# A change to a kernel

A Trainium2 kernel in raw Bass. Each change is traced through the code before it is run; then its result is given, and at the end why.

## The inputs

From the reference program:

~~~python
D_MODEL = 1024
BATCH = 1
SEQ = 256
DEPTH = 2
N_HEADS = 16
HEAD_DIM = D_MODEL // N_HEADS
ROPE_THETA = 10000.0
N_MIXERS = 2
DN_ALPHA = (2 * DEPTH) ** 0.25
DN_BETA = (8 * DEPTH) ** -0.25
LN_EPS = 1e-5
NEG = -1e30
FORCE = 1e9
NSA_KV_GROUPS = 4
NSA_HPG = N_HEADS // NSA_KV_GROUPS
NSA_KV_DIM = NSA_KV_GROUPS * HEAD_DIM
NSA_CMP_LEN = 32
NSA_CMP_STRIDE = 16
NSA_CMP_HIDDEN = 256
NSA_SEL_BLOCK = 64
NSA_SEL_TOPN = 16
NSA_WINDOW = 512
NSA_QB = 64
NSA_IN_DIM = D_MODEL + 6 * NSA_KV_DIM + 3 * N_HEADS
MOBA_BLOCK = 256
MOBA_TOPK = 3
MOBA_QB = 16
MOBA_IN_DIM = 3 * D_MODEL
N_EXPERTS = 16
N_GROUPS = 4
EXPERTS_PER_GROUP = N_EXPERTS // N_GROUPS
TOP_K = 2
D_EXPERT = 512
N_NSA_LAYERS = (DEPTH + 1) // 2
N_MOBA_LAYERS = DEPTH // 2
kernel_name = 'nsa_moba_interleaved_grouped_moe_deepnorm'
~~~

The reference program's inputs, by name, type and shape:

~~~text
x: float32 [1, 256, 1024]
nsa_w_in: float32 [1, 1024, 2608]
nsa_w_out: float32 [1, 1024, 1024]
nsa_cmp_k_w1: float32 [1, 2048, 256]
nsa_cmp_k_w2: float32 [1, 256, 64]
nsa_cmp_v_w1: float32 [1, 2048, 256]
nsa_cmp_v_w2: float32 [1, 256, 64]
nsa_cmp_k_pos: float32 [1, 32, 64]
nsa_cmp_v_pos: float32 [1, 32, 64]
moba_w_in: float32 [1, 1024, 3072]
moba_w_out: float32 [1, 1024, 1024]
router_w: float32 [1024, 16]
router_bias: float32 [16]
moe_w_gate: float32 [2, 16, 1024, 512]
moe_w_up: float32 [2, 16, 1024, 512]
moe_w_down: float32 [2, 16, 512, 1024]
ln_g: float32 [2, 2, 1024]
ln_b: float32 [2, 2, 1024]
~~~

## The kernel

This version passes the check below. Parts that the changes do not touch are left out, as marked.

~~~python
from collections import namedtuple
from contextlib import ExitStack
import numpy as np
import concourse.bass as bass
from concourse import mybir
F32 = mybir.dt.float32
F32R = mybir.dt.float32r
BF16 = mybir.dt.bfloat16
I32 = mybir.dt.int32
ALU = mybir.AluOpType
ACT = mybir.ActivationFunctionType
AX = mybir.AxisListType
P = 128
D, S = 1024, 256
T = S // P
KJ = D // P
H, DH = 16, 64
G, HPG = 4, 4
UNIT = 512
NEG = -1e30
ALPHA = 4.0 ** 0.25
EPS = 1e-5
CL, CS = 32, 16
NC = (S - CL) // CS + 1
CH = 256
E, EG = 16, 4
# ... lines 27 to 29 left out
SLOTS = 64
ROUNDS = S // SLOTS
WBUF = 3
SLOT = 8
DUOS = PAIRS // 2
CONST = {}
# ... lines 36 to 46 stand in the diff
        at, n = CONST[name]
        c[:a.shape[0], at:at + n] = a.reshape(a.shape[0], n)
    p = np.arange(P)
    put("ident", np.eye(P))
    put("alphai", np.eye(P) * ALPHA)
    put("causal", np.where(p[None, :] > p[:, None], NEG, 0.0))
# ... lines 53 to 56 left out
    def rope(pos):
        ang = pos.astype(f)[:, None] * inv[None, :]
        cos, sin = np.cos(ang), np.sin(ang)
        return np.concatenate([cos, cos], 1), np.concatenate([-sin, sin], 1)
    cos, sin = rope(np.arange(S))
    tiles = lambda a: a.reshape(T, P, -1).transpose(1, 0, 2)
    put("cosk", tiles(cos))
    put("sink", tiles(sin))
# ... lines 65 to 77 stand in the diff
    return c
def build(nc, x, consts, w_in0, w_out0, cmp_kw1, cmp_kw2, cmp_vw1, cmp_vw2, cmp_kpos, cmp_vpos,
          w_in1, w_out1, router_w, router_b, w_gate, w_up, w_down, ln_g, ln_b, out):
    ctx = ExitStack()
    with ctx:
        def sb(name, shape, dt=F32):
            return ctx.enter_context(nc.sbuf_tensor(name, shape, dt))
        def sem(name):
            return ctx.enter_context(nc.semaphore(name))
# ... lines 87 to 93 stand in the diff
        R2 = sb("R2", [P, T * D])
        R3 = sb("R3", [P, T * D])
# ... lines 96 to 106 stand in the diff
            at, n = CONST[name]
            return cst[:, at:at + n]
        ident = const("ident")
# ... lines 110 to 116 stand in the diff
        xTr = R3[:, :].rearrange("p (j t) -> p j t", j=KJ)
        Xp = [v[:, :, :].rearrange("p j t -> p (j t)").rearrange("p (a j c) -> p a j c", a=T, j=KJ) for v in (xh, xl)]
        XeT = [v[:, :].rearrange("p (j c) -> p j c", j=KJ) for v in (R2, R3)]
        Y = R6[:, 1024:1024 + D]
        stage = [R6[:, n * UNIT:(n + 1) * UNIT] for n in range(2)]
# ... lines 122 to 137 stand in the diff
        hid = R4[:, 0:FE]
        sg = R4[:, FE:2 * FE]
        hT = R4[:, 2 * FE:3 * FE].rearrange("p (k c) -> p k c", k=FJ)
# ... lines 141 to 143 left out
        gates = tiny(T * 3 * H).rearrange("p (a h) -> p a h", a=T)
        posT = tiny(2 * 16).rearrange("p (w m) -> p w m", w=2)
        sums = tiny(12).rearrange("p (b t a) -> p b t a", b=3, t=T)
        nmax = tiny(8).rearrange("p (b a h) -> p b a h", b=2, a=T)
        coef = tiny(12).rearrange("p (b t a) -> p b t a", b=3, t=T)
# ... lines 149 to 157 left out
        ch = tiny(T * E * EG)
        rank = tiny(T * E)
        sel2 = tiny(T * E)
        gs = tiny(T * EG)
        gsel = tiny(T * EG)
        sel = tiny(T * E).rearrange("p (a e) -> p a e", a=T)
# ... lines 164 to 169 stand in the diff
        cmpw_used = sem("cmpw_used")
        bconst = sem("bconst")
        out_done = sem("out_done")
        padded, round_over = sem("padded"), sem("round_over")
        dve_step, pool_step = sem("dve_step"), sem("pool_step")
        LS = namedtuple("LS", "xt xh xt_sb proj rope_mul roped copied tr tr_copied s_done mx exp coef scaled "
# ... lines 176 to 185 stand in the diff
            return 2 * (k * T + t) + w + 1
        RT = namedtuple("RT", "xt xt_sb logits score sel pos table over xp xl ln_in")
        R = RT(*(sem(f"route_{n}") for n in RT._fields))
        rbase = [RT(*[0] * len(RT._fields)), RT(4, 4, 1, 1, 1, 1, 1, 1, T, T, 32)]
        RD = namedtuple("RD", "gate_done up_done gathered onehot gp silu h xe gt gt_copied ht ht_sb y0 y y_d y_a comb")
        main = RD(*(sem(f"{n}_main") for n in RD._fields))
        XD = namedtuple("XD", "w " + " ".join(RD._fields) + " shift")
        spare = [XD(*(sem(f"{n}_more{l}") for n in XD._fields)) for l in range(2)]
# ... lines 194 to 209 left out
        def wait_consumed(eng, what):
# ... lines 211 to 216 left out
            elif n in OUT:
                l, w = divmod(OUT.index(n), 2)
                eng.wait_ge(L.mix, base[l].mix + 2 * w + 2)
            else:
                eng.wait_ge(w_lo, chunk(n, KJ - 1) + 1)
        GATES = 5 * KJ
        chunk = lambda u, j: u * KJ + j if u < 5 else GATES + 1 + (u - 7) * KJ + j
        def wait_buffer(eng, c):
# ... lines 225 to 227 left out
            if c == GATES:
                eng.wait_ge(L.proj, 11)
                return
            l, v, j = (0, c // KJ, c % KJ) if c < GATES else (1, (c - GATES - 1) // KJ, (c - GATES - 1) % KJ)
            if j == KJ - 1:
                eng.wait_ge(L.proj, base[l].proj + 2 * (v + 1))
            else:
                eng.wait_ge(w_used, (5 * l + v) * (KJ - 1) + j + 1)
        def ropes(l, n):
            return max(0, min(n + 1 - ROPE0[l], ROPED[l]))
# ... lines 238 to 246 stand in the diff
            def unit_src(u):
                if u < 5:
                    return w_in0[:, NSA_COLS[u]:NSA_COLS[u] + UNIT]
# ... lines 250 to 254 left out
            def slot_free(what):
                if AT[what] >= SLOT:
                    wait_consumed(sp, STREAM[AT[what] - SLOT])
# ... lines 258 to 276 left out
            def load_expert(n):
# ... lines 278 to 281 left out
                sp.dma_start(in_slot(what), expert_src(l, 2 * i + k % 2, k // 2)).then_inc(landing(what, 0)[0], 16)
            def load_ln(k, signal):
                l, s = k // 2, k % 2
                sp.dma_start(lnw[:, 0], ln_g[l, s:s + 1].to_broadcast([P, D])).then_inc(signal, 16)
                sp.dma_start(lnw[:, 1], ln_b[l, s:s + 1].to_broadcast([P, D])).then_inc(signal, 16)
            def spare_rounds(rd, l):
                with sp.Fori(0, ROUNDS - 1) as rho:
                    with sp.Fori(0, PAIRS) as i:
                        experts = [sp.snap(2 * i), sp.snap(2 * i + 1)]
                        sp.wait_ge(rd.gathered, sp.snap(2 * i + 2 * PAIRS * rho + 1))
                        for k in range(3):
                            for e in range(2):
                                sp.dma_start(ring[:, 2 * k + e], expert_src(l, experts[e], k)).then_inc(rd.w, 16)
                    sp.wait_ge(rd.comb, T * PAIRS * (rho + 1))
                    sp.sem_inc(round_over, 1)
# ... lines 297 to 304 stand in the diff
            sp.dma_start(wgt[:, :, :], w_in0[:, 2560:2608].rearrange("(j p) n -> p j n", p=P)).then_inc(s_in, 16)
            sp.dma_start(rw[:, :, :], router_w.rearrange("(j p) n -> p j n", p=P)).then_inc(s_in, 16)
            sp.dma_start(rb, router_b.to_broadcast([P, E])).then_inc(s_in, 16)
# ... lines 308 to 313 left out
            for l in range(2):
# ... lines 315 to 321 left out
                sp.wait_ge(L.pt, B.pt + len(ITEMS[l]))
# ... lines 323 to 325 left out
                sp.wait_ge(N.x_ready, ready(2 * l, T - 1, 1))
# ... lines 327 to 329 left out
                sp.wait_ge(R.over, C.over + 1)
                most = sp.value_load(over[0:1, 0:1], min_val=0, max_val=S)
                with sp.If(most > SLOTS):
                    sp.wait_ge(main.comb, T * PAIRS * (l + 1))
# ... lines 334 to 338 left out
        def bc(ap, axis, n):
            ap = ap.unsqueeze(axis)
            shape = list(ap.shape)
            shape[axis] = n
            return ap.to_broadcast(shape)
        V = [R4[:, 0:D].rearrange("p (a c) -> p a c", a=T), R4[:, :].rearrange("p (a c) -> p a c", a=T)]
        kT = R3[:, :].rearrange("p (j t) -> p j t", t=S)
        @block.tensor
        def _(pe):
            mm, tp = nc.tensor.matmul, nc.tensor.transpose
# ... lines 349 to 355 left out
            def project(l, i):
# ... lines 357 to 363 left out
                for j in range(KJ):
                    c = chunk(U0[l] + i, j)
                    pe.wait_ge(w_lo, c + 1)
                    for a in range(T):
                        to, tok = ps[:, (n + a) % 4, :], slice(a * P, (a + 1) * P)
# ... lines 369 to 371 left out
                        if j == KJ - 1:
                            last.then_inc(L.proj, 1)
                    if j < KJ - 1:
                        last.then_inc(w_used, 1)
            def transpose_roped(l, r):
                B = base[l]
                pe.wait_ge(L.roped, B.roped + r + 1)
                if r >= 2:
                    pe.wait_ge(L.tr_copied, B.tr_copied + r - 1)
                elif l == 0:
                    pe.wait_ge(stat_done, 4)
# ... lines 383 to 386 left out
                last.then_inc(L.tr, 1)
            def scores(l, m):
                B = base[l]
                jq, br, jk, _ = ITEMS[l][m]
                if m == 0:
                    pe.wait_ge(L.tr_copied, B.tr_copied + 8)
                    pe.wait_ge(L.copied, B.copied + copies(l, LAST[l] - 1))
                    pe.wait_ge(bconst, 3)
                if m >= 2:
                    pe.wait_ge(L.exp, B.exp + m - 1)
# ... lines 397 to 426 stand in the diff
                jq, br, _, cols = ITEMS[l][m]
                nb = BRANCHES[l]
                pe.wait_ge(L.pt_sb, B.pt_sb + 2 * m + 2)
# ... lines 430 to 461 stand in the diff
                B = base[l]
                for a in range(T):
                    if a:
                        pe.wait_ge(L.ot_sb, B.ot_sb + H // 2)
                    for w in range(2):
                        seed(a, w, False)
                for w, parts in ((0, ((0, 0), (0, 1), (1, 0), (1, 1))), (1, ((0, 0), (1, 0), (0, 1), (1, 1)))):
                    u = OUT[2 * l + w]
                    for n, (h, a) in enumerate(parts):
# ... lines 471 to 475 left out
                        if h:
                            last.then_inc(L.mix, 1)
# ... lines 478 to 480 left out
            def logits(l, a):
                pe.wait_ge(R.xt_sb, rbase[l].xt_sb + 2 * a + 2)
# ... lines 483 to 508 left out
            def from_hidden(rd, slots, order):
                for k, w in order:
                    for e in range(2):
                        at = (2 * k + w) * UNIT
# ... lines 513 to 583 left out
            for l in range(2):
                B, C = base[l], rbase[l]
                for a in range(T):
                    transpose_tile(a, L.xt, (lambda w: pe.wait_ge(x_in, 16)) if l == 0 else
                                   (lambda w: pe.wait_ge(N.x_ready, ready(1, a, w))))
                pe.wait_ge(L.xt_sb, B.xt_sb + 4)
                project(l, 0)
                project(l, 1)
                if l == 0:
                    pe.wait_ge(L.copied, B.copied + 2)
                    for w in range(2):
                        for g in range(G):
# ... lines 596 to 598 left out
                            if g % 2:
                                last.then_inc(kcvc_t, 1)
# ... lines 601 to 604 left out
                    for w in range(2):
                        for h in range(2):
                            pe.wait_ge(*landing(("cmp", w), h))
# ... lines 608 to 614 stand in the diff
                    transpose_roped(0, 3)
# ... lines 616 to 622 stand in the diff
                    pe.wait_ge(L.rope_mul, B.rope_mul + ropes(0, 6))
                    pe.wait_ge(w_lo, GATES + 1)
                    for a in range(T):
                        for j in range(KJ):
                            for k, (xs, ws) in enumerate(((xh, wh), (xh, wl), (xl, wh))):
                                cols = ws[:, GATES % WBUF, j * 3 * H:(j + 1) * 3 * H]
# ... lines 629 to 645 stand in the diff
                        transpose_roped(1, r + 1)
                        project(1, 2 + r // 2)
                attention(l)
                mix_out(l)
                transpose_tile(0, R.xt, lambda w: pe.wait_ge(N.x_ready, ready(2 * l, 0, w)))
# ... lines 651 to 653 left out
                transpose_tile(1, R.xt, lambda w: pe.wait_ge(N.x_ready, ready(2 * l, 1, w)))
# ... lines 655 to 662 left out
                mm(ps[0:1, 1, 2 * E:3 * E], ones[:, 0:1], sel[:, 1], start=False, stop=True).then_inc(R.pos, 1)
# ... lines 664 to 672 left out
        def _(act):
            copy = nc.scalar.copy
            def transposed(dst, a, signal, at, done):
                act.wait_ge(signal, at + 2 * a + 1)
# ... lines 677 to 731 left out
            for l in range(2):
                B, C = base[l], rbase[l]
                for n in range(4):
                    act.wait_ge(L.xt, B.xt + n + 1)
                    a, w = divmod(n, 2)
                    copy(xh[:, 4 * w:4 * w + 4, a * P:(a + 1) * P], ps[:, n, :].rearrange("p (j t) -> p j t", j=4)
                         ).then_inc(L.xh, 1)
                if l == 0:
                    for i in range(5):
                        for j in range(KJ):
                            split_hi(i, j)
                            if i == 1 and j in (1, 3):
                                n = j // 2
                                act.wait_ge(L.proj, B.proj + n + 1)
# ... lines 746 to 755 stand in the diff
                                act.wait_ge(L.rope_mul, n - 1)
                                c = 256 * (n // 2 - 1)
                                copy(V[0][:, n % 2, c:c + 256], ps[:, n % 4, 256:512]).then_inc(L.copied, 1)
                            if i in (3, 4) and j in (1, 2):
                                tr_copy(0, 2 * (i - 3) + j - 1)
                    wait_buffer(act, GATES)
                    act.wait_ge(s_in, 112)
                    copy(wh[:, GATES % WBUF, 0:KJ * 3 * H], wgt[:, :, :].rearrange("p j c -> p (j c)")).then_inc(w_hi, 1)
# ... lines 764 to 777 stand in the diff
                        copy(V[1][:, c % 2, (c // 2) * UNIT:(c // 2 + 1) * UNIT], ps[:, c % 4, :]).then_inc(L.copied, 1)
                    for i in range(6):
                        for j in range(KJ):
# ... lines 781 to 784 left out
                                values(j // 2 - 2)
                    values(2)
                    values(3)
# ... lines 788 to 813 stand in the diff
                for a in range(T):
                    transposed(xTr, a, R.xt, C.xt, R.xt_sb)
                    rows_hi(a)
# ... lines 817 to 828 left out
        def _(pool):
            tt = nc.gpsimd.tensor_tensor
            steps = [0]
            def step(ins):
                steps[0] += 1
                ins.then_inc(pool_step, 1)
                pool.wait_ge(pool_step, steps[0])
            def weigh(rd, e0, n):
                return tt(GP[:, :, 0:n], Pm[:, :, 0:n], bc(gate[:, :, e0], 3, SLOTS), ALU.mult).then_inc(rd.gp, 1)
            def experts(l):
                rd = main
                for g in range(DUOS):
# ... lines 841 to 843 left out
                        pool.wait_ge(rd.gt, 2 * n)
                    weigh(rd, slice(4 * g, 4 * g + 4), 4)
            def spare_round(rd, rho):
# ... lines 847 to 855 stand in the diff
                B, C = base[l], rbase[l]
                for r in range(8):
                    pool.wait_ge(L.rope_mul, B.rope_mul + r + 1)
                    n = 256 if l == 0 and r < 4 else UNIT
# ... lines 860 to 879 stand in the diff
                        tt(rstd[:, t:t + 1], ve[:, t:t + 1], half[:, t:t + 1], ALU.pow).then_inc(N.rstd, 1)
                    if k == 2 * l:
                        for a in range(T):
                            pool.wait_ge(R.xp, C.xp + a + 1)
                            tt(Xp[1][:, a], X[:, a].rearrange("p (c j) -> p j c", j=KJ), Xp[0][:, a], ALU.subtract
# ... lines 885 to 896 left out
        def _(dve):
            tt, ts, copy = nc.vector.tensor_tensor, nc.vector.tensor_scalar, nc.vector.tensor_copy
            stt = nc.vector.scalar_tensor_tensor
            steps = [0]
            def step(ins):
                steps[0] += 1
                ins.then_inc(dve_step, 1)
                dve.wait_ge(dve_step, steps[0])
            def transposed(dst, a, signal, at, done):
# ... lines 906 to 915 stand in the diff
                    dve.wait_ge(L.xh, base[l].xh + n + 1)
                    j, t = slice(4 * w, 4 * w + 4), slice(a * P, (a + 1) * P)
                    tt(xl[:, j, t], ps[:, n, :].rearrange("p (j t) -> p j t", j=4), xh[:, j, t], ALU.subtract).then_inc(L.xt_sb, 1)
            def split_lo(u, j):
                c = chunk(u, j)
                dve.wait_ge(w_hi, c + 1)
                tt(wl[:, c % WBUF], in_slot(("unit", u))[:, j * UNIT:(j + 1) * UNIT], wh[:, c % WBUF], ALU.subtract).then_inc(w_lo, 1)
            def windows(w, gp):
                dve.wait_ge(s_in, 112)
                dve.wait_ge(kcvc_t, 2 * w + gp + 1)
                for par in range(2):
                    h = slice(64 * par, 64 * par + 64)
# ... lines 928 to 934 stand in the diff
            def rope(l, r):
                B = base[l]
                n = ROPE0[l] + r
                dve.wait_ge(L.proj, B.proj + n + 1)
                if r >= 2:
                    dve.wait_ge(L.tr, B.tr + r - 1)
                a = n % 2
                isq = r >= 4 if l == 0 else r < 4
                nh = 4 if l == 0 and r < 4 else 8
                cos = const("cosq" if isq else "cosk")[:, a * DH:(a + 1) * DH]
                sin = const("sinq" if isq else "sink")[:, a * DH:(a + 1) * DH]
                src, to, to_b = ps[:, n % 4, 0:nh * DH], stage[r % 2][:, 0:nh * DH], rope_b[r % 2][:, 0:nh * DH]
                if l == 0 and nh == 8:
                    src = src.rearrange("p (a i c) -> p a i c", a=2, i=4)
                    to, to_b = (v.rearrange("p (i a c) -> p a i c", a=2, i=4) for v in (to, to_b))
                else:
                    src, to, to_b = (v.rearrange("p (h c) -> p h c", h=nh) for v in (src, to, to_b))
                rope_mul(src, to, to_b, cos, sin).then_inc(L.rope_mul, 1)
            def rope_mul(src, to, to_b, cos, sin):
# ... lines 954 to 957 left out
                tt(to, src, like(cos, DH), ALU.mult)
                tt(to_b[..., 0:32], src[..., 32:64], like(sin[:, 0:32], 32), ALU.mult)
                return tt(to_b[..., 32:64], src[..., 0:32], like(sin[:, 32:64], 32), ALU.mult)
            def attention_max(l, m):
# ... lines 962 to 976 stand in the diff
                dve.wait_ge(L.exp, B.exp + m + 1)
                if m >= 3:
                    dve.wait_ge(L.scaled, B.scaled + m - 2)
                c = coef[:, m % 3]
                last = nc.vector.reciprocal(c, sums[:, m % 3])
# ... lines 982 to 986 left out
                last.then_inc(L.coef, 1)
            def layer_norm(k, t, signal, counts, ln_in, ln_n):
# ... lines 989 to 993 left out
                ts(ve[:, t:t + 1], mv[:, t, 1:2], EPS, None, ALU.add).then_inc(N.stats, 1)
                dve.wait_ge(ln_in, ln_n)
                for w in range(2):
                    c = slice(w * UNIT, (w + 1) * UNIT)
                    last = stt(X[:, t, c], ps[:, 4 + 2 * t + w, :], mv[:, t, 0:1], lnw[:, 0, c], ALU.subtract, ALU.mult)
                    if w == 0:
                        first = steps[0] = steps[0] + 1
# ... lines 1001 to 1004 left out
                for w in range(2):
                    c = slice(w * UNIT, (w + 1) * UNIT)
                    dve.wait_ge(dve_step, first + w)
# ... lines 1008 to 1083 left out
            def spare_round(rd, rho):
                ts(pos, pos, float(-SLOTS), None, ALU.add).then_inc(rd.shift, 1)
# ... lines 1086 to 1098 left out
            for l in range(2):
                B, C = base[l], rbase[l]
                if l == 0:
                    for a in range(T):
                        split_x(0, a)
                    for i in range(5):
                        for j in range(KJ):
# ... lines 1106 to 1108 left out
                            if i >= 2 and j in (2, 5):
                                rope(0, 2 * (i - 2) + j // 5)
                            if i in (2, 3) and j in (3, 6):
                                windows(i - 2, j // 6)
                    dve.wait_ge(w_hi, GATES + 1)
                    tt(wl[:, GATES % WBUF, 0:KJ * 3 * H], wgt[:, :, :].rearrange("p j c -> p (j c)"),
                       wh[:, GATES % WBUF, 0:KJ * 3 * H], ALU.subtract).then_inc(w_lo, 1)
# ... lines 1116 to 1127 stand in the diff
                    step(last)
                else:
                    for i in range(6):
                        for j in range(KJ):
                            split_lo(7 + i, j)
                            if 1 <= i <= 4 and j in (2, 5):
                                rope(1, 2 * (i - 1) + j // 5)
                n, nb = len(ITEMS[l]), BRANCHES[l]
                for m in range(n + 4):
                    if m < n:
# ... lines 1138 to 1147 stand in the diff
                        copy(OT[jq], ps[:, 6 + jq % 2, 0:S]).then_inc(L.ot_sb, 1)
                for t in range(T):
                    layer_norm(2 * l, t, L.mix, [B.mix + t + 1, B.mix + t + 3], L.ln_in, B.ln_in + 32)
                    transposed(xTr, t, R.xt, C.xt, R.xt_sb)
# ... lines 1152 to 1191 left out
~~~

## The check

Each version is built for the chip and then run in the instruction-level simulator with its race detector on. The run must end, and the outputs must be finite and agree with the reference within bounds. A version can fail by a data race, a semaphore race, a deadlock, NaN or inf, wrong values, a read of memory that it has not written, or a refusal by the build. The simulator fills memory that was never written with NaN and refuses most reads of bytes that still belong to an earlier tile. The race detector takes semaphore waits and drains, with what follows from them, as order. Queue order serves between TensorE's matmuls and transposes, except in the row-tile case below; on another engine it does not order a compute instruction's write after an earlier compute instruction's read, whatever the distance. It also counts as data races, when nothing orders them, two engines on one PSUM bank and 32-partition quadrant, reads included; two matmuls from different row tiles of one tiling mode into one bank and quadrant; and two Pool instructions in which different Q7 cores both read or both write the same 16 partitions, the cores being counted from each operand's start partition. A wait on an engine's compute instruction covers its earlier compute instructions. Most reads of SBUF or PSUM bytes last written under another tensor's name are refused, padding included.

## Change 1, to the kernel above

~~~diff
--- before.py
+++ after.py
@@ -36,11 +36,10 @@
 _at = 0
 for _name, _n in (("ident", P), ("alphai", P), ("causal", P), ("before", P), ("ones", P),
                   ("cosq", T * DH), ("sinq", T * DH), ("cosk", T * DH), ("sink", T * DH),
-                  ("ccos", DH), ("csin", DH), ("slot", SLOTS), ("lower", EG * EG), ("valid", T), ("cmask", T * G * DH)):
+                  ("ccos", DH), ("csin", DH), ("slot", SLOTS), ("lower", EG * EG), ("valid", T), ("cmask", T * CS), ("side", 2)):
     CONST[_name] = (_at, _n)
     _at += _n
 NCONST = _at
-NKEPT = NCONST - CONST["cmask"][1]
 def constants():
     c = np.zeros((P, NCONST), np.float32)
     def put(name, a):
@@ -65,13 +64,13 @@
     put("cosq", tiles(cos * f(DH ** -0.5)))
     put("sinq", tiles(sin * f(DH ** -0.5)))
     end = np.arange(NC) * CS + CL - 1
-    cos, sin = rope(end)
+    cos, sin = (np.pad(v, ((0, CS - NC), (0, 0))) for v in rope(end))
     put("ccos", np.tile(cos, (G, 1)))
     put("csin", np.tile(sin, (G, 1)))
-    m = np.full((S, G, DH), NEG, f)
-    for g in range(G):
-        m[:, g, g * NC:(g + 1) * NC] = np.where(end[None, :] <= np.arange(S)[:, None], 0.0, NEG)
-    put("cmask", tiles(m.reshape(S, G * DH)))
+    m = np.full((S, CS), NEG, f)
+    m[:, 0:NC] = np.where(end[None, :] <= np.arange(S)[:, None], 0.0, NEG)
+    put("cmask", tiles(m))
+    put("side", (p[:, None] // CS % 2 == np.arange(2)[None, :]) * 1.0)
     put("valid", tiles((np.arange(S) >= CL - 1)[:, None] * 1.0))
     put("slot", np.broadcast_to(np.arange(SLOTS), (P, SLOTS)))
     put("lower", np.broadcast_to((np.arange(EG)[None, :] < np.arange(EG)[:, None]) * 1.0, (P, EG, EG)))
@@ -87,7 +86,7 @@
         ring = sb("ring", [P, SLOT, KJ * UNIT])
         wh = sb("wh", [P, WBUF, UNIT], F32R)
         wl = sb("wl", [P, WBUF, UNIT], F32R)
-        cst = sb("cst", [P, NKEPT])
+        cst = sb("cst", [P, NCONST])
         X = sb("X", [P, T, D])
         xh = sb("xh", [P, KJ, S], F32R)
         xl = sb("xl", [P, KJ, S], F32R)
@@ -96,11 +95,11 @@
         R4 = sb("R4", [P, T * D])
         R5 = sb("R5", [P, 3 * D])
         R6 = sb("R6", [P, 3 * D])
-        small = sb("small", [P, 768])
+        small = sb("small", [P, 832])
         rw = sb("rw", [P, KJ, E])
         identb = sb("identb", [P, P], BF16)
         causalb = sb("causalb", [P, P], BF16)
-        cmaskb = sb("cmaskb", [P, T, G, DH], BF16)
+        cmaskb = sb("cmaskb", [P, T, CS], BF16)
         over = sb("over", [1, 2], I32)
         ps = ctx.enter_context(nc.psum_tensor("ps", [P, 8, 512], F32))
         def const(name):
@@ -110,7 +109,7 @@
         used = [0]
         def tiny(n):
             used[0] += n
-            assert used[0] <= 768
+            assert used[0] <= 832
             return small[:, used[0] - n:used[0]]
         qT = R2[:, :].rearrange("p (j t) -> p j t", j=KJ)
         OT = [R6[:, 1536 + j * S:1536 + (j + 1) * S] for j in range(6)] + [R5[:, 2304 + j * S:2304 + (j + 1) * S] for j in range(2)]
@@ -122,16 +121,18 @@
         rope_b = [R6[:, (2 + n) * UNIT:(3 + n) * UNIT] for n in range(2)]
         Pb = [R5[:, n * 768:(n + 1) * 768] for n in range(3)]
         PTb = [R6[:, n * 768:(n + 1) * 768].rearrange("p (a k) -> p a k", a=2) for n in range(2)]
-        wgt = R5[:, 1920:2304].rearrange("p (j c) -> p j c", j=KJ)
-        cmask = R3[:, 0:T * G * DH]
+        wgt = R5[:, 2048:2432].rearrange("p (j c) -> p j c", j=KJ)
         lnw = R5[:, 0:2 * D].rearrange("p (w c) -> p w c", w=2)
-        stat_kv = [R5[:, n * 960:(n + 1) * 960].rearrange("p (m g n) -> p m g n", m=CL // 2, g=G) for n in range(2)]
+        stat_kv = [R5[:, n * 1024:(n + 1) * 1024].rearrange("p (m g n) -> p m g n", m=CL // 2, g=G) for n in range(2)]
         raw = R2[:, :].rearrange("p (a g u c) -> p a g u c", a=T, g=2 * G, u=2)
         hg = R4[:, D:D + CH]
-        hgT = R4[:, D + 256:D + 512].rearrange("p (k c) -> p k c", k=2)
+        hgT = R4[:, D + 256:D + 384].rearrange("p (k c) -> p k c", k=2)
         w2 = R4[:, D + 512:D + 768].rearrange("p (w k c) -> p w k c", w=2, k=2)
         kcT = R4[:, D + 768:D + 832]
-        vc = R4[:, D + 832:D + 896]
+        Pc = R4[:, D:D + 512]
+        vblk = R4[:, D + 512:D + 768].rearrange("p (u c) -> p u c", u=2)
+        vcols = R3[:, D + 256:D + 768].rearrange("p (k u c) -> p k u c", k=2, u=2)
+        PTc = R3[:, D + 256:D + 768].rearrange("p (u t) -> p u t", u=2)
         kca = R3[:, D:D + 64]
         kcb = R3[:, D + 64:D + 128]
         kcr = R3[:, D + 128:D + 256]
@@ -164,6 +165,8 @@
         wsum = tiny(T)
         pos = tiny(T * E).rearrange("p (a e) -> p a e", a=T)
         gate = tiny(T * E).rearrange("p (a e) -> p a e", a=T)
+        cmax = tiny(T * H)
+        csum = tiny(T * H)
         x_in, ident_in, c_in, s_in = sem("x_in"), sem("ident_in"), sem("c_in"), sem("s_in")
         landed = [[sem(f"landed{s}_{h}") for h in range(2)] for s in range(SLOT)]
         w_hi, w_lo, w_used = sem("w_hi"), sem("w_lo"), sem("w_used")
@@ -176,10 +179,11 @@
                               "pt pt_sb pv ot_sb mix ln_in")
         L = LS(*(sem(n) for n in LS._fields))
         base = [LS(*[0] * len(LS._fields)),
-                LS(xt=4, xh=4, xt_sb=4, proj=11, rope_mul=8, roped=8, copied=7, tr=8, tr_copied=8, s_done=24, mx=24, exp=24,
-                   coef=24, scaled=24, pt=24, pt_sb=48, pv=24, ot_sb=8, mix=4, ln_in=32)]
-        kcvc_t, stat_done, gelu, hg_t, hgt_sb, w2_done, kc_rope, kc_add, vc_done, kct, kct_sb, hg_zero = (
-            sem(n) for n in "kcvc_t stat_done gelu hg_t hgt_sb w2_done kc_rope kc_add vc_done kct kct_sb hg_zero".split())
+                LS(xt=4, xh=4, xt_sb=4, proj=11, rope_mul=8, roped=8, copied=7, tr=8, tr_copied=8, s_done=16, mx=16, exp=16,
+                   coef=16, scaled=16, pt=16, pt_sb=32, pv=16, ot_sb=8, mix=4, ln_in=32)]
+        kcvc_t, stat_done, gelu, hg_t, hgt_sb, w2_done, kc_rope, kc_add, kct, kct_sb = (
+            sem(n) for n in "kcvc_t stat_done gelu hg_t hgt_sb w2_done kc_rope kc_add kct kct_sb".split())
+        c_scored, c_less, c_exp, c_scaled, c_t, c_t_sb = (sem(f"cmp_{n}") for n in "scored less exp scaled t t_sb".split())
         LN = namedtuple("LN", "stats rstd x_ready")
         N = LN(*(sem(f"ln_{n}") for n in LN._fields))
         def ready(k, t, w):
@@ -238,9 +242,9 @@
         def copies(l, n):
             return min(n + 1, 6) + (n >= 10) if l == 0 else max(0, n + 1 - 8)
         ITEMS = [[(jq, br, 2 * (br - 1) + jq // 4, [256 * (br - 1) + 64 * (2 * (jq // 4) + a) for a in range(2)])
-                  for jq in range(H // 2) for br in (1, 2, 0)],
+                  for jq in range(H // 2) for br in (1, 2)],
                  [(j, 1, j, [128 * j + 64 * a for a in range(2)]) for j in range(H // 2)]]
-        BRANCHES = [3, 1]
+        BRANCHES = [2, 1]
         block = ctx.enter_context(nc.Block())
         @block.sync
         def _(sp):
@@ -297,8 +301,7 @@
             sp.dma_start(X[:, :, :], x.rearrange("(a p) c -> p a c", p=P)).then_inc(x_in, 16)
             sp.dma_start(cst[:, 0:P], consts[:, 0:P]).then_inc(ident_in, 16)
             load_unit(0)
-            sp.dma_start(cst[:, P:], consts[:, P:NKEPT]).then_inc(c_in, 16)
-            sp.dma_start(cmask, consts[:, NKEPT:]).then_inc(c_in, 16)
+            sp.dma_start(cst[:, P:], consts[:, P:]).then_inc(c_in, 16)
             for s, (w2_, pos_) in enumerate(((cmp_kw2, cmp_kpos), (cmp_vw2, cmp_vpos))):
                 sp.dma_start(w2[:, s], w2_.rearrange("(k p) n -> p k n", p=P)).then_inc(s_in, 16)
                 sp.dma_start(posT[:, s], pos_).then_inc(s_in, 16)
@@ -397,30 +400,22 @@
                 half_ = [slice(64 * a, 64 * a + 64) for a in range(2)]
                 banks = [2 * (m % 2) + a for a in range(2)]
                 for t in range(T):
-                    at, n = (t * P, (t + 1) * P) if br else (t * DH, DH)
+                    at, n = t * P, (t + 1) * P
                     for a in range(2):
                         mm(ps[:, banks[a], at:at + n], qT[half_[a], jq, t * P:(t + 1) * P],
-                           kT[half_[a], jk, 0:n] if br else kcT[half_[a], :], start=True, stop=False)
+                           kT[half_[a], jk, 0:n], start=True, stop=False)
                     for a in range(2):
-                        if br:
-                            last = mm(ps[:, banks[a], at + t * P:at + n], identb[:, :], causalb[:, :], start=False, stop=True)
-                        else:
-                            last = mm(ps[:, banks[a], at:at + n], identb[:, :], cmaskb[:, t, 2 * (jq // 4) + a, :],
-                                      start=False, stop=True)
+                        last = mm(ps[:, banks[a], at + t * P:at + n], identb[:, :], causalb[:, :], start=False, stop=True)
                 last.then_inc(L.s_done, 1)
             def transpose_probs(l, m):
                 B = base[l]
                 pe.wait_ge(L.scaled, B.scaled + m + 1)
                 if m >= 1:
                     pe.wait_ge(L.pt_sb, B.pt_sb + 2 * m)
-                if ITEMS[l][m][1]:
-                    for a in range(2):
-                        for b in range(3):
-                            at = 384 * a + b * P
-                            last = tp(ps[:, 4 + a, b * P:(b + 1) * P], Pb[m % 3][:, at:at + P], ident)
-                else:
-                    for t in range(T):
-                        last = tp(ps[:, 4 + t, 0:P], Pb[m % 3][:, t * P:(t + 1) * P], ident)
+                for a in range(2):
+                    for b in range(3):
+                        at = 384 * a + b * P
+                        last = tp(ps[:, 4 + a, b * P:(b + 1) * P], Pb[m % 3][:, at:at + P], ident)
                 last.then_inc(L.pt, 1)
             def times_v(l, m):
                 B = base[l]
@@ -430,32 +425,52 @@
                 if m % nb == 0 and jq >= 2:
                     pe.wait_ge(L.ot_sb, B.ot_sb + jq - 1)
                 if m == 0 and l == 0:
-                    pe.wait_ge(kct_sb, 1)
-                    pe.wait_ge(vc_done, 1)
-                    pe.wait_ge(kc_rope, 1)
+                    pe.wait_ge(c_less, 1)
                 first, end = m % nb == 0, m % nb == nb - 1
                 o = ps[:, 6 + jq % 2, 0:S]
                 pt = PTb[m % 2]
-                if br:
-                    for a in range(2):
-                        last = mm(o[64 * a:64 * a + 64, :], V[l][:, 0, cols[a]:cols[a] + DH], pt[:, a, 0:2 * P],
-                                  start=first, stop=False, skip_group_check=True)
-                    for a in range(2):
-                        last = mm(o[64 * a:64 * a + 64, P:2 * P], V[l][:, 1, cols[a]:cols[a] + DH], pt[:, a, 2 * P:3 * P],
-                                  start=False, stop=end, skip_group_check=True)
-                else:
-                    for a in range(2):
-                        h = slice(64 * a, 64 * a + 64)
-                        last = mm(o[h, :].rearrange("p (t c) -> p t c", t=T), vc[h, :], pt[h, :, 0:P],
-                                  start=False, stop=end, skip_group_check=True)
+                for a in range(2):
+                    last = mm(o[64 * a:64 * a + 64, :], V[l][:, 0, cols[a]:cols[a] + DH], pt[:, a, 0:2 * P],
+                              start=first, stop=False, skip_group_check=True)
+                for a in range(2):
+                    last = mm(o[64 * a:64 * a + 64, P:2 * P], V[l][:, 1, cols[a]:cols[a] + DH], pt[:, a, 2 * P:3 * P],
+                              start=False, stop=end and l == 1, skip_group_check=True)
+                if l == 0 and end:
+                    pe.wait_ge(c_t_sb, 1)
+                    rows = slice(32 * (jq % 4), 32 * (jq % 4) + 32)
+                    last = mm(o, vblk[rows, jq // 4, :], PTc[rows, jq // 4, :], start=False, stop=True, skip_group_check=True)
                 last.then_inc(L.pv, 1)
+            def compressed_scores():
+                pe.wait_ge(kct_sb, 1)
+                for a in range(2):
+                    mm(ps[:, 6 + a, 0:T * P], identb[:, :], bc(cmaskb[:, :, :], 2, H // 2), start=True, stop=False,
+                       skip_group_check=True)
+                for t in range(T):
+                    for jq in range(H // 2):
+                        for a in range(2):
+                            h, g = slice(64 * a, 64 * a + 64), 2 * (jq // 4) + a
+                            at = t * P + jq * CS
+                            last = mm(ps[:, 6 + a, at:at + CS], qT[h, jq, t * P:(t + 1) * P], kcT[h, g * CS:(g + 1) * CS],
+                                      start=False, stop=True, skip_group_check=True)
+                last.then_inc(c_scored, 1)
+            def compressed_probs_transposed():
+                pe.wait_ge(c_scaled, 1)
+                for u in range(2):
+                    for t in range(T):
+                        at = (t * 2 + u) * P
+                        last = tp(ps[:, 7, u * S + t * P:u * S + (t + 1) * P], Pc[:, at:at + P], ident)
+                last.then_inc(c_t, 1)
             def attention(l):
                 n = len(ITEMS[l])
                 for m in range(n + 3):
                     if m < n:
                         scores(l, m)
+                    if l == 0 and m == 1:
+                        compressed_scores()
                     if 2 <= m < n + 2:
                         transpose_probs(l, m - 2)
+                    if l == 0 and m == 3:
+                        compressed_probs_transposed()
                     if m >= 3:
                         times_v(l, m - 3)
             def mix_out(l):
@@ -608,7 +623,7 @@
                     pe.wait_ge(stat_done, 8)
                     for m in range(CL // 2):
                         for w in range(2):
-                            last = mm(ps[64 * w:64 * w + G * NC, 6, 0:CH], stat_kv[w][:, m].rearrange("p g n -> p (g n)"),
+                            last = mm(ps[64 * w:64 * w + 64, 6, 0:CH], stat_kv[w][:, m].rearrange("p g n -> p (g n)"),
                                       in_slot(("cmp", w))[:, m * CH:(m + 1) * CH], start=(m == 0), stop=(m == CL // 2 - 1))
                     last.then_inc(cmpw_used, 1)
                     transpose_roped(0, 2)
@@ -616,7 +631,7 @@
                     project(0, 4)
                     transpose_roped(0, 4)
                     transpose_roped(0, 5)
-                    pe.wait_ge(gelu, 2)
+                    pe.wait_ge(gelu, 1)
                     for k in range(2):
                         last = tp(ps[:, 7, k * P:(k + 1) * P], hg[:, k * P:(k + 1) * P], ident)
                     last.then_inc(hg_t, 1)
@@ -629,17 +644,19 @@
                                 last = mm(ps[:, 10 % 4, a * 64:a * 64 + 3 * H], xs[:, j, a * P:(a + 1) * P], cols,
                                           start=(j == 0 and k == 0), stop=(j == KJ - 1 and k == 2))
                     last.then_inc(L.proj, 1)
-                    pe.wait_ge(hgt_sb, 1)
+                    pe.wait_ge(hgt_sb, 3)
                     pe.wait_ge(s_in, 112)
-                    for w in range(2):
+                    for k in range(2):
+                        mm(ps[0:64, 6, 0:DH], hgT[:, k, 0:64], w2[:, 0, k, :], start=(k == 0), stop=(k == 1))
+                    for u in range(2):
                         for k in range(2):
-                            last = mm(ps[0:G * NC, 6, w * DH:(w + 1) * DH], hgT[:, k, 64 * w:64 * w + G * NC],
-                                      w2[:, w, k, :], start=(k == 0), stop=(k == 1))
+                            last = mm(ps[:, 6, (1 + u) * DH:(2 + u) * DH], vcols[:, k, u],
+                                      w2[:, 1, k, :], start=(k == 0), stop=(k == 1))
                     last.then_inc(w2_done, 1)
                     transpose_roped(0, 6)
                     transpose_roped(0, 7)
                     pe.wait_ge(kc_add, 1)
-                    tp(ps[:, 7, 256:256 + G * NC], kcr[0:G * NC, :], ident[0:G * NC, 0:G * NC]).then_inc(kct, 1)
+                    tp(ps[:, 7, 256:320], kcr[0:64, :], ident[0:64, 0:64]).then_inc(kct, 1)
                 else:
                     for r in range(0, 8, 2):
                         transpose_roped(1, r)
@@ -746,10 +763,7 @@
                                 copy(raw[:, n], bc(ps[:, n, :].rearrange("p (g c) -> p g c", g=2 * G), 2, 2)).then_inc(L.copied, 1)
                             if i == 4 and j == 6:
                                 act.wait_ge(cmpw_used, 1)
-                                act.wait_ge(hg_zero, 1)
-                                for w in range(2):
-                                    r = slice(64 * w, 64 * w + G * NC)
-                                    nc.scalar.activation(hg[r, :], ps[r, 6, 0:CH], ACT.Gelu_apprx_tanh).then_inc(gelu, 1)
+                                nc.scalar.activation(hg, ps[:, 6, 0:CH], ACT.Gelu_apprx_tanh).then_inc(gelu, 1)
                             if i in (2, 3) and j in (4, 7):
                                 n = 2 * (i - 1) + j // 7
                                 act.wait_ge(L.proj, B.proj + n + 1)
@@ -764,14 +778,17 @@
                     tr_copy(0, 4)
                     tr_copy(0, 5)
                     act.wait_ge(hg_t, 1)
-                    copy(hgT, ps[:, 7, 0:2 * P].rearrange("p (k c) -> p k c", k=2)).then_inc(hgt_sb, 1)
+                    copy(hgT, ps[:, 7, 0:2 * P].rearrange("p (k c) -> p k c", k=2)[:, :, 0:64]).then_inc(hgt_sb, 1)
+                    for k in range(2):
+                        copy(vcols[:, k].rearrange("p u (i c) -> p u i c", i=4),
+                             bc(ps[:, 7, k * P + 64:(k + 1) * P].rearrange("p (u c) -> p u c", u=2), 2, 4)).then_inc(hgt_sb, 1)
                     act.wait_ge(L.proj, B.proj + 11)
                     nc.scalar.activation(gates, ps[:, 2, 0:128].rearrange("p (a h) -> p a h", a=T)[:, :, 0:3 * H],
                                          ACT.Sigmoid).then_inc(L.copied, 1)
                     tr_copy(0, 6)
                     tr_copy(0, 7)
                     act.wait_ge(kct, 1)
-                    copy(kcT[:, 0:G * NC], ps[:, 7, 256:256 + G * NC]).then_inc(kct_sb, 1)
+                    copy(kcT, ps[:, 7, 256:320]).then_inc(kct_sb, 1)
                 else:
                     def values(c):
                         act.wait_ge(L.proj, B.proj + 9 + c)
@@ -788,26 +805,23 @@
                 n = len(ITEMS[l])
                 for m in range(n + 2):
                     if m < n:
-                        br = ITEMS[l][m][1]
                         act.wait_ge(L.mx, B.mx + m + 1)
                         if m >= 3:
                             act.wait_ge(L.pt, B.pt + m - 2)
                         for t in range(T):
                             for a in range(2):
-                                if br:
-                                    c, w = t * P, (t + 1) * P
-                                    to = Pb[m % 3][:, 384 * a + c:384 * a + c + w]
-                                else:
-                                    c, w = t * DH, DH
-                                    to = Pb[m % 3][:, (2 * t + a) * DH:(2 * t + a + 1) * DH]
+                                c, w = t * P, (t + 1) * P
+                                to = Pb[m % 3][:, 384 * a + c:384 * a + c + w]
                                 last = nc.scalar.activation(to, ps[:, 2 * (m % 2) + a, c:c + w], ACT.Exp,
                                                             bias=nmax[:, m % 2, t, a:a + 1],
                                                             accum_out=sums[:, m % 3, t, a:a + 1])
                         last.then_inc(L.exp, 1)
+                    if l == 0 and m == 1:
+                        act.wait_ge(c_less, 1)
+                        nc.scalar.activation(Pc, Pc, ACT.Exp).then_inc(c_exp, 1)
                     if m >= 2:
                         act.wait_ge(L.pt, B.pt + m - 1)
-                        w = 384 if ITEMS[l][m - 2][1] else P
-                        copy(PTb[m % 2][:, 1, 0:w], ps[:, 5, 0:w]).then_inc(L.pt_sb, 1)
+                        copy(PTb[m % 2][:, 1, :], ps[:, 5, 0:3 * P]).then_inc(L.pt_sb, 1)
                 def rows_hi(a):
                     act.wait_ge(N.x_ready, ready(2 * l, a, 1))
                     copy(Xp[0][:, a], X[:, a].rearrange("p (c j) -> p j c", j=KJ)).then_inc(R.xp, 1)
@@ -847,9 +861,8 @@
                 with pool.Fori(0, PAIRS) as i:
                     pool.wait_ge(rd.onehot, pool.snap(i + PAIRS * rho + 1))
                     weigh(rd, bass.ds(2 * i, 2), 2)
-            nc.gpsimd.memset(hg, 0.0).then_inc(hg_zero, 1)
-            step(nc.gpsimd.memset(kcT, 0.0))
-            step(nc.gpsimd.memset(vc, 0.0))
+            for w in range(2):
+                step(nc.gpsimd.memset(stat_kv[w][:, :, :, NC:CS], 0.0))
             step(nc.gpsimd.memset(half, -0.5))
             pool.sem_inc(padded, 1)
             for l in range(2):
@@ -860,20 +873,15 @@
                     tt(stage[r % 2][:, 0:n], stage[r % 2][:, 0:n], rope_b[r % 2][:, 0:n], ALU.add).then_inc(L.roped, 1)
                     if l == 0 and r == 7:
                         pool.wait_ge(kc_rope, 1)
-                        n = G * NC
+                        n = 64
                         tt(kcr[0:n, :].rearrange("p (u c) -> p u c", u=2), bc(kca[0:n, :], 1, 2), bc(kcb[0:n, :], 1, 2),
                            ALU.add).then_inc(kc_add, 1)
                 for m in range(len(ITEMS[l])):
                     pool.wait_ge(L.coef, B.coef + m + 1)
                     c = coef[:, m % 3]
-                    if ITEMS[l][m][1]:
-                        p3 = Pb[m % 3].rearrange("p (a k) -> p a k", a=2)
-                        tt(p3[:, :, 0:P], p3[:, :, 0:P], bc(c[:, 0], 2, P), ALU.mult)
-                        last = tt(p3[:, :, P:3 * P], p3[:, :, P:3 * P], bc(c[:, 1], 2, 2 * P), ALU.mult)
-                    else:
-                        p4 = Pb[m % 3][:, 0:4 * DH].rearrange("p (t a k) -> p t a k", t=T, a=2)
-                        last = tt(p4, p4, bc(c, 3, DH), ALU.mult)
-                    last.then_inc(L.scaled, 1)
+                    p3 = Pb[m % 3].rearrange("p (a k) -> p a k", a=2)
+                    tt(p3[:, :, 0:P], p3[:, :, 0:P], bc(c[:, 0], 2, P), ALU.mult)
+                    tt(p3[:, :, P:3 * P], p3[:, :, P:3 * P], bc(c[:, 1], 2, 2 * P), ALU.mult).then_inc(L.scaled, 1)
                 for k in (2 * l, 2 * l + 1):
                     for t in range(T):
                         pool.wait_ge(N.stats, k * T + t + 1)
@@ -906,10 +914,10 @@
                 dve.wait_ge(signal, at + 2 * a + 2)
                 copy(dst[:, 4:8, a * P:(a + 1) * P], ps[:, 2 * a + 1, :].rearrange("p (j t) -> p j t", j=4)).then_inc(done, 1)
             def mask_copies():
-                dve.wait_ge(c_in, 32)
+                dve.wait_ge(c_in, 16)
                 copy(identb[:, :], ident).then_inc(bconst, 1)
                 copy(causalb[:, :], const("causal")).then_inc(bconst, 1)
-                copy(cmaskb[:, :, :, :], cmask.rearrange("p (t g k) -> p t g k", t=T, g=G)).then_inc(bconst, 1)
+                copy(cmaskb[:, :, :], const("cmask").rearrange("p (t k) -> p t k", t=T)).then_inc(bconst, 1)
             def split_x(l, a):
                 for w in range(2):
                     n = 2 * a + w
@@ -928,7 +936,7 @@
                     src = ps[h, 4 + 2 * w + gp, :].rearrange("p (g n m) -> p g n m", g=2, m=2 * 8)
                     for half_ in range(2):
                         s4 = src[:, :, half_:half_ + NC, par:16:2]
-                        d4 = stat_kv[w][h, 8 * half_:8 * half_ + 8, 2 * gp:2 * gp + 2, :].rearrange("p m g n -> p g n m")
+                        d4 = stat_kv[w][h, 8 * half_:8 * half_ + 8, 2 * gp:2 * gp + 2, 0:NC].rearrange("p m g n -> p g n m")
                         pp = bc(bc(posT[h, w, 8 * half_:8 * half_ + 8], 1, NC), 1, 2)
                         last = tt(d4, s4, pp, ALU.add)
                     last.then_inc(stat_done, 1)
@@ -962,15 +970,30 @@
                 B = base[l]
                 dve.wait_ge(L.s_done, B.s_done + m + 1)
                 b = 2 * (m % 2)
-                if ITEMS[l][m][1]:
-                    for t in range(T):
-                        last = nc.vector.tensor_reduce(nmax[:, m % 2, t, :], ps[:, b:b + 2, t * P:t * P + (t + 1) * P],
-                                                       AX.X, ALU.max, negate=True)
-                else:
-                    last = nc.vector.tensor_reduce(nmax[:, m % 2].rearrange("p t a -> p a t"),
-                                                   ps[:, b:b + 2, 0:2 * DH].rearrange("p a (t k) -> p a t k", t=T),
+                for t in range(T):
+                    last = nc.vector.tensor_reduce(nmax[:, m % 2, t, :], ps[:, b:b + 2, t * P:t * P + (t + 1) * P],
                                                    AX.X, ALU.max, negate=True)
                 last.then_inc(L.mx, 1)
+            def compressed_less_max():
+                dve.wait_ge(c_scored, 1)
+                scores_ = ps[:, 6:8, 0:T * P].rearrange("p a (k n) -> p a k n", n=CS)
+                pairs = lambda v: v.rearrange("p (k a) -> p a k", a=2)
+                step(nc.vector.tensor_reduce(pairs(cmax), scores_, AX.X, ALU.max, negate=True))
+                tt(Pc.rearrange("p (k a n) -> p a k n", a=2, n=CS), scores_, bc(pairs(cmax), 3, CS), ALU.add
+                   ).then_inc(c_less, 1)
+            def compressed_scale():
+                dve.wait_ge(c_exp, 1)
+                p3 = Pc.rearrange("p (h n) -> p h n", n=CS)
+                step(nc.vector.tensor_reduce(csum, p3, AX.X, ALU.add))
+                step(nc.vector.reciprocal(csum, csum))
+                for t in range(T):
+                    c = csum[:, t * H:(t + 1) * H].rearrange("p (u i a) -> p u i a", u=2, a=2)
+                    last = tt(c, c, gates[:, t, 0:H].rearrange("p (u a i) -> p u i a", u=2, a=2), ALU.mult)
+                step(last)
+                tt(p3, p3, bc(csum, 2, CS), ALU.mult).then_inc(c_scaled, 1)
+            def compressed_copy():
+                dve.wait_ge(c_t, 1)
+                copy(PTc, ps[:, 7, :].rearrange("p (u t) -> p u t", u=2)).then_inc(c_t_sb, 1)
             def coefficients(l, m):
                 B = base[l]
                 jq, br, _, _ = ITEMS[l][m]
@@ -1116,12 +1139,12 @@
                     for r in (6, 7):
                         rope(0, r)
                     dve.wait_ge(w2_done, 1)
-                    n = G * NC
+                    n = 64
                     rope_mul(ps[0:n, 6, 0:DH], kca[0:n, :], kcb[0:n, :], const("ccos")[0:n, :], const("csin")[0:n, :]
                              ).then_inc(kc_rope, 1)
-                    dve.wait_ge(padded, 1)
-                    copy(vc[0:n, :], ps[0:n, 6, DH:2 * DH])
-                    copy(vc[64:64 + n, :], ps[0:n, 6, DH:2 * DH]).then_inc(vc_done, 1)
+                    for a in range(2):
+                        ts(vblk[:, :, a * DH:(a + 1) * DH], ps[:, 6, DH:3 * DH].rearrange("p (u c) -> p u c", u=2),
+                           const("side")[:, a:a + 1], None, ALU.mult)
                     dve.wait_ge(L.copied, 7)
                     for t in range(T):
                         last = ts(gates[:, t, 0:H], gates[:, t, 0:H], const("valid")[:, t:t + 1], None, ALU.mult)
@@ -1138,10 +1161,15 @@
                         attention_max(l, m)
                     if 1 <= m <= n:
                         coefficients(l, m - 1)
+                    if l == 0 and m == 1:
+                        compressed_less_max()
                     if 2 <= m < n + 2:
                         dve.wait_ge(L.pt, B.pt + m - 1)
-                        w = 384 if ITEMS[l][m - 2][1] else P
-                        copy(PTb[m % 2][:, 0, 0:w], ps[:, 4, 0:w]).then_inc(L.pt_sb, 1)
+                        copy(PTb[m % 2][:, 0, :], ps[:, 4, 0:3 * P]).then_inc(L.pt_sb, 1)
+                    if l == 0 and m == 2:
+                        compressed_scale()
+                    if l == 0 and m == 3:
+                        compressed_copy()
                     if m >= 4 and (m - 4) % nb == nb - 1:
                         dve.wait_ge(L.pv, B.pv + m - 3)
                         jq = (m - 4) // nb
~~~

### Trace

1. The diff, in order.
   - Constants: `cmask` shrinks to T*CS = 32 columns and `side` (2) is new. `ccos`/`csin` are padded to 16 rows per group, and `cst` holds all constants.
   - Buffers: `small` becomes 832 and `cmaskb` [P,2,16]. `wgt` moves to R5[2048:2432], `stat_kv` takes 1024 each, and `hgT` is 128 wide. New views are `Pc` R4[1024:1536], `vblk` R4[1536:1792], and `vcols`/`PTc` R3[1280:1792]. `cmax` and `csum` are new.
   - Semaphores: layer-1 bases become 16/32. `vc_done` and `hg_zero` go; six `cmp_*` arrive.
   - ITEMS[0] has 16 items and BRANCHES[0] is 2. One DMA, on `c_in`, loads the constants past `cst[:, 0:P]`.
   - PE: branch 0 leaves scores, transposes and times_v. `compressed_scores` (banks 6, 7), `compressed_probs_transposed` (bank 7) and a K=32 matmul per head pair arrive, and the w2 products are widened.
   - ACT: one gelu, three hgT/vcols copies, and an Exp on Pc.
   - Pool: memsets of the stat_kv pad. DVE: the vblk scaling and three compressed helpers.

2. Constants and space. `cst` grows by 34 fp32 and `small` by 64, while `cmaskb` falls from 1024 to 64 bytes per partition. That is a net decrease, so no sum is needed. `c_in` reaches 16 from its one DMA, and the wait is 16. `cmax` and `csum` add 2*32 = 64, matching 832 - 768.

3. Who orders the Pool pad in `stat_kv` before the PE read of all 64 columns? `padded` is no longer awaited in printed lines. The matmuls wait `stat_done` 8, whose last increment comes from `windows` at i=3, j=6. Before it, DVE ran `rope(0, 2)` and `rope(0, 3)`, which wait L.tr 1 and 2. Each `L.tr` follows a PE wait on `L.roped`, and Pool's first roped add comes after its stepped memsets. Ordered.

4. `wgt` now overlaps OT[6] (2304:2560) and Pb[2] (1536:2304). ACT writes Pb[2] after L.proj 11, for which PE waited `w_lo` GATES + 1 (DVE's read), and DVE waited `w_hi` (ACT's read). DVE writes OT[6] far later, behind L.pv. That closes both. `stat_kv` ends at 2048, exactly where `wgt` begins.

5. Bank 6, hidden layer: rows 0:64 and 64:128 are both fully written, 256 columns, so gelu over 128 partitions reads written data. `gelu` 1 matches its single increment. `hgt_sb` gets 1 + 2 = 3, and PE waits 3.

6. Layout of V. The source is 64 columns as u=2, c=32, repeated i=4 times, so each `vcols[:, k, u]` has 128 columns. Output row 32i + 16a + n holds group 2u + a. `side` keeps row p where p//16%2 == a, into columns 64a. `Pc` for (t, jq, a, n) sits at 256t + 32jq + 16a + n; the transpose at (2t+u)*128 puts it on row 32(jq%4) + 16a + n. The K=32 slice therefore meets the right V. jq=0: rows 0:32, u=0; jq=5: rows 32:64, u=1; jq=7: rows 96:128, u=1. Consistent.

7. Accumulation. The seed with `start=True` writes columns 0:256 of banks 6 and 7 on every quadrant. Later K=64 matmuls add because the Trainium skill's PSUM page says a matmul without first_mm adds where the bit is set. Row tile 0 uses bank 6 and row tile 64 uses bank 7, so two row tiles do not share a bank here. Pad column 15 is NEG and its key is zero, so it is finite. Rows with every key masked give 16 ones, and the `valid` factor in the gate zeroes them.

8. Reused SBUF. `vblk` overwrites `w2` after DVE waits `w2_done`. `PTc` overwrites `vcols`, which PE read before `w2_done`. `Pc` overwrites `hg`/`hgT` after c_scored, later in PE order than their reads. In layer 0 kT uses R3[0:1024], so PTc is clear of it.

9. New PSUM traffic in bank 6, with its order. DVE after the ropes runs:
   `dve.wait_ge(w2_done, 1)`, `rope_mul(ps[0:n, 6, 0:DH], ...).then_inc(kc_rope, 1)`, then
   `ts(vblk[:, :, a * DH:(a + 1) * DH], ps[:, 6, DH:3 * DH]..., const("side")[:, a:a + 1], None, ALU.mult)` for a=0 and 1, with no increment.
   These two read bank 6, columns 64:192, all partitions. The earlier form ended in `.then_inc(vc_done, 1)`. The next DVE signals after them come from `step(last)` (dve_step) and then L.mx at m=0.

10. Does PE wait for those reads before it rewrites bank 6? `compressed_scores` begins with `pe.wait_ge(kct_sb, 1)` and then `mm(ps[:, 6 + a, 0:T * P], identb..., start=True)`, columns 0:256. The chain of kct_sb runs: ACT copy, `kct`, PE transpose, `kc_add`, Pool, `kc_rope`. That last increment sits on the rope_mul before the two vblk instructions, so it covers nothing later.

11. Other PE waits between w2_done and that point: roped 7 and 8 come from Pool, after ropes 6 and 7, earlier on DVE. `scores(0, 0)` waits tr_copied 8 (ACT copies), copied 7 (ACT's gates, after L.proj 11) and bconst 3. The bconst copies are not in the fully printed tail from `for r in (6, 7)` to `step(last)`, so they precede the vblk instructions or sit in an unrelated place; they read constants only. `scores(0, 1)` has m < 2 and waits on no exp. `compressed_scores` comes next, before `transpose_probs` at m=2. L.mx 1, which would cover the vblk reads through ACT's exp, is first reached by PE only at `scores(0, 2)`. Nothing orders the reads.

12. Later waits: `c_less` in times_v m=0 orders vblk before its use, but that comes after the seed. Bank 7's former reader is the ACT kcT copy, covered by kct_sb. PE transposes into bank 7 wait c_scaled, after DVE's c_less reads.

13. Deadlock check. DVE m=1 does max(1), coefficients(0), then less_max, needing c_scored, which PE gives at m=1. ACT m=1 then exps, DVE scales at m=2, PE transposes at m=3, DVE copies at m=3, and PE consumes at item 1 (m=4). No cycle. Pb counts are 16 items, bases 16 and 32, consistent.

14. Weighing. The layout, counts and numbers hold. The one hole is in bank 6: the PE seed matmul against the two DVE vblk reads, on all four quadrants, with no wait between them. It exists on every schedule as a missing order, even if DVE usually finishes first. The forecast is that the race detector reports a PSUM data race there, before any wrong value shows.

Verdict before the run: it fails with a data race (chance of passing: 8 in 100).

### Result

The version failed with a data race.

~~~text
PsumBankConflict: PSUM bank conflict (core 0): PE WRITE(ps) and the earlier DVE READ(ps) both use PSUM bank 6, partitions 0-31, and nothing orders them: the earlier instruction is DVE instruction #93 and engine PE is only synchronized with DVE instructions through #91.
Prior Instruction I-4934 : DVE TensorScalarPtr out=[dt.float32@R4_set+1600:[[2048, 128], [128, 2], [1, 64]]] in=[dt.float32@ps_set+3136:[[4096, 128], [1, 128]], dt.float32@cst_set+1395:[[1396, 128], [1, 1]]] op0=AluOpType.mult reverse0=False op1=AluOpType.bypass reverse1=False apply_transpose=False is_tensor_scalar_addr=False is_scalar_tensor_tensor=False is_tensor_tensor_scan=False negate_second_output=False 
Current Instruction I-924 :  PE Matmult wait:S[kct_sb]>=1 out=[dt.float32@ps_set+3072:[[4096, 128], [1, 256]]] in=[dt.bfloat16@cmaskb_set:[[32, 128], [16, 2], [0, 8], [1, 16]], dt.bfloat16@identb_set:[[128, 128], [1, 128]]] start_tensor_calc=True stop_tensor_calc=False tile_size=(128, 128) tile_position=(0, 0) 
~~~

## Trying a fix

Steps 9 to 11 found this fault. DVE #93, writing R4+1600 from ps+3136, is the a=1 `vblk` read of bank 6; PE, synchronized through #91, seeds ps+3072. Waiting for L.mx 1, after `scores(0, 1)`, covers both reads without another semaphore.

~~~diff
--- before.py
+++ after.py
@@ -443,4 +443,5 @@
             def compressed_scores():
                 pe.wait_ge(kct_sb, 1)
+                pe.wait_ge(L.mx, 1)
                 for a in range(2):
                     mm(ps[:, 6 + a, 0:T * P], identb[:, :], bc(cmaskb[:, :, :], 2, H // 2), start=True, stop=False,
~~~

DVE signals L.mx 1 after both `vblk` instructions, so the seed follows their reads. That signal needs only `scores(0, 0)`, already issued, so no cycle forms, and the second L.mx increment comes after the first, as for the ACT wait. No count or space changes. The K=32 products into banks 6 and 7 are separated by the ot_sb waits. The remaining risk is a later fault that the first report hid, in values or in left-out lines. Chance of passing: 80 in 100.

The patched version passed the check.

The pass confirms that waiting for L.mx 1 closes the bank 6 hole, and the check found no second fault; the patched version was not run on a chip. It cures the fault with more order than needed: the seed now also waits for DVE's gate scaling and the first `attention_max`. An increment on the second `vblk` instruction, with a PE wait for it, would be narrower. "That signal needs only `scores(0, 0)`" is false: DVE first passes `dve.wait_ge(L.copied, 7)`, a count that PE had already waited for in `scores(0, 0)`.

## Why change 1 failed

The deciding rule, from the check and the Trainium skill's PSUM page, is that two engines on one bank and quadrant need an order, reads included. Before the change, `times_v` at m=0 waited `vc_done` before its first write to bank 6. The page says the chip does not arbitrate: an overlap ends in status 1004 and mostly wrong read data, and an early seed would replace the values for `vblk`. A chip is exposed to harm; whether its timing overlaps was not run.

The trace in hindsight. The trace's forecast was right. Step 10 decided it, by following the awaited semaphore back to an increment before the two reads; step 11 excluded the other waits and named the signal that the patch uses. Step 11 rested partly on left-out lines: the place where `mask_copies` is called and the value of `LAST` behind "copied 7". The message settles that doubt for this pair. The patched version's pass leaves the pad, layout and cycle checks of steps 3 to 8 and 13 unopposed in the simulator.

To carry over. When a change makes an engine write a PSUM bank earlier than before, list the last reads and writes by the other engines in the quadrants of that bank that it writes. Check that a wait, directly or through other engines, reaches an increment on each of them or on a later compute instruction or drain of the same engine, not only on an earlier instruction of the same engine.
